# A change to a kernel

A Trainium2 kernel in Tile for eight cores. Each change is traced through the code before it is run; then its result is given, and at the end why.

## The inputs

From the reference program:

~~~python
D_MODEL = 1024
BATCH = 1
SEQ = 1024
DEPTH = 1
CHUNK = 64
MEM_TOKENS = 256
SSM_WIDTH = D_MODEL // 2
SSM_GROUP_CH = 16
SSM_GROUPS = SSM_WIDTH // SSM_GROUP_CH
SSM_STATE = 64
FOX_WIDTH = D_MODEL - SSM_WIDTH
FOX_HEAD_DIM = 64
FOX_HEADS = FOX_WIDTH // FOX_HEAD_DIM
Q_BLOCK = 128
IN_PROJ_COLS = SSM_WIDTH + 3 * FOX_WIDTH + FOX_HEADS
XA_HEADS = 4
XA_HEAD_DIM = D_MODEL // XA_HEADS
FFN_HIDDEN = int(math.ceil(8 * D_MODEL / 3 / 256) * 256)
RMS_EPS = 1e-6
NEG_INF = -1e30
DT_MIN = 1e-3
DT_MAX = 1e-1
kernel_name = "hybrid_s5_fox_memxattn_block"
~~~

The reference program's inputs, by name, type and shape, before any split over the cores:

~~~text
x: bfloat16 [1, 1024, 1024]
mem: bfloat16 [1, 256, 1024]
mix_pre_g: bfloat16 [1024]
w_in: bfloat16 [1024, 2056]
ssm_a_re: bfloat16 [32, 64]
ssm_a_im: bfloat16 [32, 64]
ssm_log_dt: bfloat16 [32]
ssm_b_re: bfloat16 [32, 64, 16]
ssm_b_im: bfloat16 [32, 64, 16]
ssm_c_re: bfloat16 [32, 16, 64]
ssm_c_im: bfloat16 [32, 16, 64]
ssm_d: bfloat16 [512]
ssm_glu_w: bfloat16 [512, 512]
ssm_glu_b: bfloat16 [512]
fox_f_bias: bfloat16 [8]
ssm_out_g: bfloat16 [512]
fox_out_g: bfloat16 [512]
w_out: bfloat16 [1024, 1024]
mix_post_g: bfloat16 [1024]
xa_pre_g: bfloat16 [1024]
mem_g: bfloat16 [1024]
xa_wq: bfloat16 [1024, 1024]
xa_wkv: bfloat16 [1024, 2048]
xa_wo: bfloat16 [1024, 1024]
xa_post_g: bfloat16 [1024]
ffn_pre_g: bfloat16 [1024]
w_gate: bfloat16 [1024, 2816]
w_up: bfloat16 [1024, 2816]
w_down: bfloat16 [2816, 1024]
ffn_post_g: bfloat16 [1024]
~~~

## The kernel

This version passes the check below. Parts that the changes do not touch are left out, as marked.

~~~python
import math
from contextlib import ExitStack
import concourse.bass as bass
import concourse.tile as tile
from concourse import mybir
BF = mybir.dt.bfloat16
FH = mybir.dt.float16
F32 = mybir.dt.float32
ALU = mybir.AluOpType
ACT = mybir.ActivationFunctionType
AX = mybir.AxisListType
P = 128
TWO_PI = 6.2831845
MAGIC = 12582912.0
EPS = 1e-6
NCORES = 8
HID = 2816
def input_shard_spec():
    eight = ("core_a", "core_b", "hbm")
    four = ("core_a", "core_b")
    return {
        "mem": (None, "hbm", None),
# ... lines 23 to 34 left out
def bc(ap, axis, n):
    u = ap.unsqueeze(axis)
    shape = list(u.shape)
    shape[axis] = n
    return u.broadcast_to(shape)
def kernel(tc: tile.TileContext, ins: dict, outs: list) -> None:
    nc = tc.nc
    with nc.allow_non_contiguous_dma(reason="small parameter loads"):
        _body(tc, ins, outs)
def _body(tc, ins, outs):
    nc = tc.nc
    V, S, G, T, Y = nc.vector, nc.scalar, nc.gpsimd, nc.tensor, nc.sync
# ... lines 47 to 49 left out
    with ctx:
        per = ctx.enter_context(tc.sbuf_pool(name="per", bufs=1))
        ps = ctx.enter_context(tc.psum_pool(name="ps", bufs=1))
        def bank(shape, dt=F32, name="bk"):
            return ps.tile(shape, dt, name=name, tag="s", bufs=3)
        def mbank(shape, dt=F32, name="mb"):
            return ps.tile(shape, dt, name=name, tag="m", bufs=1)
        def wide(shape, dt=F32, name="wd"):
            return ps.tile(shape, dt, name=name, tag="w", bufs=2)
        pidS = S.partition_id()
        pidY = Y.partition_id()
        ident = per.tile([P, P], BF, name="ident")
        idh = per.tile([P, P], FH, name="idh")
        wo_all = per.tile([P, 8, 1024], BF, name="wo_all", tag="wout")
        wos = wo_all[:, 0:4]
        wof = wo_all[:, 4:8]
        glw = per.tile([64, 8, 512], BF, name="glw", tag="glw")
        mn_all = per.tile([P, 8, 2048], FH, name="mn_all", tag="mnall")
        gt = per.tile([64, 8, P], FH, name="gt")
        fx = per.tile([P, 8, 64], FH, name="fx")
        xown = per.tile([P, 1024], BF, name="xown")
        g_mpost = per.tile([P, 1024], BF, name="g_mpost")
        g_xpost = per.tile([P, 1024], BF, name="g_xpost")
        g_fpost = per.tile([P, 1024], BF, name="g_fpost")
        gains = per.tile([P, 32], F32, name="gains")
        gmem, gxa, gffn = gains[:, 0:8], gains[:, 8:16], gains[:, 16:24]
        gso, gfo = gains[:, 24:28], gains[:, 28:32]
        glb = per.tile([1, 512], BF, name="glb")
        ones = per.tile([P, P], BF, name="ones")
        mhalf = per.tile([P, 8], F32, name="mhalf")
# ... lines 80 to 82 left out
        xp = early_stack.enter_context(tc.sbuf_pool(name="xp", bufs=1))
        wr = ea.tile([P, 8, 4, 64], BF, name="wr", tag="rot")
        wf = ea.tile([P, 8, 1], BF, name="wf")
        gmn = ea.tile([8, P], BF, name="gmn")
        gn = ea.tile([32, P], BF, name="gn")
        par = ea.tile([64, 136], BF, name="par")
        c_b = ea.tile([64, 2, 64], BF, name="c_b")
        row = ea.tile([1, 4], BF, name="row")
        row2 = ea.tile([1, 65], BF, name="row2")
# ... lines 92 to 94 left out
        for i in range(4):
            xq.append(xp.tile([P, 2, 1024], BF, name=f"x{i}", offset=i * 4096))
        def load_x(i):
            Y.dma_start(out=xq[i][:],
                        in_=x[0, i * 256:(i + 1) * 256, :].rearrange("(t p) c -> p t c", p=P))
        def load_w(b):
            S.dma_start(out=wr[:, :, b], in_=win[:, :, bass.ds(pidS * 64 + b * 512, 64)])
        def rstd_of(dst, ssq, n, eps):
            w = ssq.shape[1]
            tmp = per.tile([P, w], F32, name="ms", tag="ms", bufs=4)
            G.tensor_scalar(out=tmp[:], in0=ssq, scalar1=1.0 / n, scalar2=eps,
                            op0=ALU.mult, op1=ALU.add)
            G.tensor_tensor(out=dst, in0=tmp[:], in1=mhalf[:, 0:w], op=ALU.pow)
        def rstd_of2(dst, sa, sb, eps):
            tmp = per.tile([P, 1], F32, name="ms1", tag="ms", bufs=4)
            G.tensor_scalar(out=tmp[:], in0=sa, scalar1=sb, scalar2=eps,
                            op0=ALU.add, op1=ALU.add)
            G.tensor_tensor(out=dst, in0=tmp[:], in1=mhalf[:, 0:1], op=ALU.pow)
        def early(shape, dt, name, **kw):
            return ea.tile(shape, dt, name=name, **kw)
        def t2k(name):
            return ea.tile([P, 512], F32, name=name, tag="t2k", bufs=4)
        def frac_neg(dst, src, tmp):
            V.tensor_scalar(out=tmp, in0=src, scalar1=MAGIC, scalar2=None, op0=ALU.add)
            V.scalar_tensor_tensor(out=dst, in0=tmp, scalar=MAGIC, in1=src,
                                   op0=ALU.subtract, op1=ALU.subtract)
# ... lines 121 to 133 left out
        S.dma_start(out=wf[:], in_=win[:, :, bass.ds(pidS + 2048, 1)])
        xt = [xq[i // 2][:, i % 2] for i in range(8)]
        G.memset(ident[:], 0.0)
        G.affine_select(out=ident[:], in_=ident[:], compare_op=ALU.not_equal, fill=1.0,
                        base=0, pattern=[[-1, P]], channel_multiplier=1)
        G.dma_start(out=row[:], in_=ins["ssm_log_dt"][:].unsqueeze(0))
        G.dma_start(out=par[:, 0:4], in_=ins["ssm_a_re"].rearrange("g n -> n g"))
        G.dma_start(out=par[:, 4:8], in_=ins["ssm_a_im"].rearrange("g n -> n g"))
        G.dma_start(out=par[:, 8:72].rearrange("p (g j) -> p g j", g=4),
                    in_=ins["ssm_b_re"].rearrange("g n j -> n g j"))
        G.dma_start(out=par[:, 72:136].rearrange("p (g j) -> p g j", g=4),
                    in_=ins["ssm_b_im"].rearrange("g n j -> n g j"))
        G.dma_start(out=c_b[:, 0], in_=ins["ssm_c_re"].rearrange("g i n -> (g i) n"))
        G.dma_start(out=c_b[:, 1], in_=ins["ssm_c_im"].rearrange("g i n -> (g i) n"))
# ... lines 148 to 154 left out
        xT = xp.tile([P, 8, 1024], BF, name="xT", offset=16384)
# ... lines 156 to 160 left out
        fN = early([P, 8], F32, "fN")
# ... lines 162 to 169 left out
        o8 = early([P, 8], F32, "o8")
        kc = early([P, 8, 5], FH, "kc")
# ... lines 172 to 183 left out
        V.tensor_scalar(out=dph2[:], in0=dph[:], scalar1=0.25, scalar2=None, op0=ALU.add)
        V.tensor_scalar(out=scl[:], in0=sgn[:], scalar1=-TWO_PI, scalar2=None, op0=ALU.mult)
        V.tensor_scalar(out=scl2[:], in0=sgn[:], scalar1=TWO_PI, scalar2=None, op0=ALU.mult)
        V.tensor_copy(out=idh[:], in_=ident[:])
        V.tensor_copy(out=idf[:], in_=ident[:])
        V.tensor_copy(out=idd[:], in_=bc(ident[0:64, 0:64], 1, 2))
# ... lines 190 to 193 left out
        gp = early([P, 4, 16, 16], BF, "gp")
        cm2 = early([P, 4, 8, 16], BF, "cm2")
# ... lines 196 to 199 left out
        tri = early([P, P], F32, "tri")
        onf = early([P, P], F32, "onf")
# ... lines 202 to 212 left out
        mem = early([P, 1024], BF, "mem")
# ... lines 214 to 231 left out
        HC = [(i * 512, min(512, HID - i * 512)) for i in range(6)]
        wud = ins["w_up"].rearrange("(k p) c -> p k c", p=P)
        wg0 = per.tile([P, 8, 512], BF, name="wg0")
        wu0 = per.tile([P, 8, 512], BF, name="wu0")
# ... lines 236 to 245 left out
        def square_x(tt):
            sq = per.tile([P, 1024], BF, name="sq", tag="sqj", bufs=2)
            S.activation(out=sq[:], in_=xt[tt], func=ACT.Square, accum_out=ssx[:, tt:tt + 1])
        def xpose(tt):
            tp = bank([P, 8, P], BF, "tp")
            for k in range(8):
                T.transpose(out=tp[:, k], in_=xt[tt][:, k * 128:(k + 1) * 128], identity=ident[:])
            return tp
        def xevac(tt, tp):
            V.tensor_copy(out=xT[:, :, tt * 128:(tt + 1) * 128], in_=tp[:])
        pab = [wide([P, 2, 512], F32, "pab") for _ in range(2)]
        def passA(g):
            for k in range(8):
                T.matmul(out=pab[g][:, 0], lhsT=wAh[:, k], rhs=xT[:, k, g * 512:g * 512 + 512],
                         start=k == 0, stop=k == 7)
        def passB(g):
            for k in range(8):
                T.matmul(out=pab[g][0:64, 1], lhsT=wBh[:, k], rhs=xT[:, k, g * 512:g * 512 + 512],
                         start=k == 0, stop=k == 7)
        def passV(g):
            pv = bank([P, 4, 65], F32, "pv")
            for j in range(4):
                tt = 4 * g + j
                for k in range(8):
                    T.matmul(out=pv[:, j], lhsT=xT[:, k, tt * 128:(tt + 1) * 128],
                             rhs=wVh[:, k], start=k == 0, stop=k == 7)
            return pv
        def stats_x(g):
            gs = slice(4 * g, 4 * g + 4)
            rstd_of(rsx[:, gs], ssx[:, gs], 1024, EPS)
        def rows_x(g):
            rbp = bank([P, 512], F32, "rbp")
            for j in range(4):
                T.matmul(out=rbp[:, j * 128:(j + 1) * 128], lhsT=bc(rsx[:, 4 * g + j], 1, P),
                         rhs=idf[:], start=True, stop=True)
            S.copy(out=rB[:, g], in_=rbp[:])
        def evac_u(g):
            V.tensor_tensor(out=uT[64:128, g * 512:g * 512 + 512], in0=pab[g][64:128, 0],
                            in1=rB[64:128, g], op=ALU.mult)
        def evac_q(g):
            V.tensor_tensor(out=qa[0:64, g * 512:g * 512 + 512], in0=pab[g][0:64, 0],
                            in1=rB[0:64, g], op=ALU.mult)
        def evac_k(g):
            V.tensor_tensor(out=ka[0:64, g * 512:g * 512 + 512], in0=pab[g][0:64, 1],
                            in1=rB[0:64, g], op=ALU.mult)
        def evac_f(g, pv):
            gs = slice(4 * g, 4 * g + 4)
            V.tensor_tensor(out=fN[:, gs], in0=pv[:, :, 64], in1=rsx[:, gs], op=ALU.mult)
        def evac_v(g, pv):
            gs = slice(4 * g, 4 * g + 4)
            V.tensor_tensor(out=vN[:, gs, 0:64], in0=pv[:, :, 0:64], in1=bc(rsx[:, gs], 2, 64),
                            op=ALU.mult)
        junk = early([P, 1], F32, "junk")
        def preload(func):
            S.activation(out=junk[:], in_=hpi[:], func=func)
        def warm(n):
            wp = mbank([P, 512], F32, "wp")
            for _ in range(n):
                T.matmul(out=wp[:], lhsT=ones[:], rhs=bc(ones[:], 1, 4), start=True, stop=True)
        def evac_vs(g, pv):
            for j in range(4):
                S.activation(out=vN[:, 4 * g + j, 0:64], in_=pv[:, j, 0:64], func=ACT.Copy,
                             scale=rsx[:, 4 * g + j:4 * g + j + 1])
# ... lines 309 to 316 left out
        T.transpose(out=gps[:], in_=gmn[:], identity=ident[0:8, 0:8])
        V.tensor_copy(out=gmix[:], in_=gps[:])
# ... lines 319 to 321 left out
        V.scalar_tensor_tensor(out=wAh[:, :, 0:64], in0=wr[:, :, 1], scalar=0.125,
                               in1=bc(gmix[:], 2, 64), op0=ALU.mult, op1=ALU.mult)
        xevac(2, tp2)
        V.tensor_tensor(out=wAh[:, :, 64:128], in0=wr[:, :, 0], in1=bc(gmix[:], 2, 64), op=ALU.mult)
        xevac(3, tp3)
        stats_x(0)
        G.tensor_tensor(out=wBh[:], in0=wr[:, :, 2], in1=bc(gmix[:], 2, 64), op=ALU.mult)
        G.tensor_tensor(out=wVh[:, :, 0:64], in0=wr[:, :, 3], in1=bc(gmix[:], 2, 64), op=ALU.mult)
        G.tensor_tensor(out=wVh[:, :, 64:65], in0=wf[:], in1=bc(gmix[:], 2, 1), op=ALU.mult)
        passA(0)
        pp = mbank([P, 140], F32, "pp")
        T.matmul(out=pp[:, 0:136], lhsT=idd[:].rearrange("p h n -> p (h n)"), rhs=par[:],
                 start=True, stop=True)
        T.matmul(out=pp[:, 136:140], lhsT=ones[0:1], rhs=row[:], start=True, stop=True)
        prm = early([P, 140], F32, "prm")
        V.tensor_copy(out=prm[:], in_=pp[:])
        are, aim = prm[:, 0:4], prm[:, 4:8]
# ... lines 339 to 348 left out
        NA = 4 * 9
# ... lines 350 to 354 left out
        rot = early([P, 2, 512], F32, "rot", tag="rot")
# ... lines 356 to 360 left out
        S.activation(out=dtt[:], in_=ldt, func=ACT.Exp)
        rows_x(0)
        passB(0)
        G.tensor_tensor(out=den[:], in0=are, in1=are, op=ALU.mult)
        G.tensor_tensor(out=w4[:], in0=aim, in1=aim, op=ALU.mult)
        G.tensor_tensor(out=den[:], in0=den[:], in1=w4[:], op=ALU.add)
        V.tensor_mul(out=lam[:], in0=are, in1=dtt[:])
        V.scalar_tensor_tensor(out=th[:], in0=aim, scalar=1.0 / (2 * math.pi), in1=dtt[:],
                               op0=ALU.mult, op1=ALU.mult)
        V.tensor_tensor(out=rk3, in0=bc(lam[:], 2, 9), in1=bc(kk[:], 1, 4), op=ALU.mult)
        S.activation(out=rk[:], in_=rk[:], func=ACT.Exp)
# ... lines 372 to 376 left out
        V.tensor_scalar(out=ph8[:], in0=thn[:], scalar1=-8.0, scalar2=None, op0=ALU.mult)
        V.tensor_scalar(out=th[:], in0=thn[:], scalar1=-1.0, scalar2=None, op0=ALU.mult)
        V.tensor_scalar(out=tmp4[:], in0=ph8[:], scalar1=MAGIC, scalar2=None, op0=ALU.add)
        V.tensor_tensor(out=a0, in0=bc(th[:], 2, 9), in1=bc(kk[:], 1, 4), op=ALU.mult)
        V.scalar_tensor_tensor(out=phr[:], in0=tmp4[:], scalar=MAGIC, in1=ph8[:],
                               op0=ALU.subtract, op1=ALU.subtract)
        G.tensor_tensor(out=rot[:, 1].rearrange("p (g c) -> p g c", g=4), in0=bc(phr[:], 2, P),
                        in1=bc(ch[:], 1, 4), op=ALU.mult)
        V.tensor_scalar(out=a1, in0=a0, scalar1=dph[:, 0:1], scalar2=None, op0=ALU.add)
        V.tensor_scalar(out=a0, in0=a0, scalar1=dph2[:, 0:1], scalar2=None, op0=ALU.add)
        V.tensor_scalar(out=arg[:, 2 * NA:2 * NA + 4], in0=th[:], scalar1=0.25, scalar2=None,
                        op0=ALU.add)
        V.tensor_copy(out=arg[:, 2 * NA + 4:2 * NA + 8], in_=th[:])
# ... lines 390 to 393 left out
        T.matmul(out=gdp[:], lhsT=ones[0:1], rhs=row2[:], start=True, stop=True)
        prd = early([P, 65], F32, "prd")
        V.tensor_copy(out=prd[:], in_=gdp[:])
        d_b, fb = prd[:, 0:64], prd[:, 64:65]
        nfb = early([P, 1], F32, "nfb")
        V.tensor_scalar(out=nfb[:], in0=fb, scalar1=-1.0, scalar2=None, op0=ALU.mult)
        gtp = mbank([P, 32], BF, "gtp")
        T.transpose(out=gtp[:], in_=gn[:], identity=ident[0:32, 0:32])
        V.tensor_copy(out=gains[:], in_=gtp[:])
# ... lines 403 to 406 left out
        stats_x(1)
        rtm = t2k("rtm")
        rfr = t2k("rfr")
        rab = t2k("rab")
        V.tensor_scalar(out=rtm[:], in0=rot[:, 1], scalar1=MAGIC, scalar2=None, op0=ALU.add)
        evac_u(0)
        V.scalar_tensor_tensor(out=rfr[:], in0=rtm[:], scalar=MAGIC, in1=rot[:, 1],
                               op0=ALU.subtract, op1=ALU.subtract)
        pv0 = passV(0)
        evac_f(0, pv0)
        S.activation(out=sc[:], in_=sc[:], func=ACT.Sin, scale=-TWO_PI)
        passA(1)
        rows_x(1)
        G.tensor_copy(out=cdup[:], in_=bc(c_b[:], 2, 2))
        cT = early([P, 2, 64], F32, "cT")
        cps = mbank([P, 2, 64], BF, "cps")
        for ri in range(2):
            T.transpose(out=cps[:, ri], in_=cdup[:, ri].rearrange("p h n -> p (h n)"),
                        identity=ident[0:64, 0:64])
        S.copy(out=cT[:], in_=cps[:])
        S.activation(out=rab[:], in_=rfr[:], func=ACT.Abs)
        S.activation(out=rot[:, 1], in_=rfr[:], func=ACT.Sin, scale=scl2[:, 0:1])
        S.activation(out=rot[:, 0], in_=rab[:], func=ACT.Sin, scale=-TWO_PI, bias=hpi[:, 0:1])
        preload(ACT.Softplus)
        evac_vs(0, pv0)
        t1 = early([P, 4, 9], F32, "t1")
        t2 = early([P, 4, 9], F32, "t2")
        abr = early([P, 4], F32, "abr")
# ... lines 435 to 439 left out
        for g in range(4):
            G.tensor_copy(out=pin[64:128, g, 7], in_=ident[64:128, 64 + g * 16:80 + g * 16])
        V.reciprocal(out=den[:], in_=den[:])
        V.tensor_mul(out=abr[:], in0=rk3[:, :, 1], in1=sc[:, 2 * NA:2 * NA + 4])
        V.tensor_mul(out=abi[:], in0=rk3[:, :, 1], in1=sc[:, 2 * NA + 4:2 * NA + 8])
        V.tensor_scalar(out=den[:], in0=den[:], scalar1=sgn[:, 0:1], scalar2=None, op0=ALU.mult)
# ... lines 446 to 466 left out
        evac_u(1)
        hh = t2k("hh")
        hu = t2k("hu")
        hh4 = hh[:].rearrange("p (g k j) -> p g k j", g=4, k=8)
        hu4 = hu[:].rearrange("p (g k j) -> p g k j", g=4, k=8)
        hb = early([P, 4, P], BF, "hb")
        G.tensor_tensor(out=hu4, in0=bc(bbi[:], 2, 8), in1=bc(t2[:, :, 0:8], 3, 16), op=ALU.mult)
        V.tensor_tensor(out=hh4, in0=bc(bbr[:], 2, 8), in1=bc(t1[:, :, 0:8], 3, 16), op=ALU.mult)
        cre = bc(cT[:, 0].rearrange("p (g i) -> p g i", g=4), 2, 9)
        cim = bc(cT[:, 1].rearrange("p (g i) -> p g i", g=4), 2, 9)
# ... lines 477 to 480 left out
        G.tensor_tensor(out=gb[:], in0=cim, in1=bc(t2[:], 3, 16), op=ALU.mult)
        dec = early([P, 4, P], F32, "dec")
        G.tensor_copy(out=dec[:], in_=bc(rk3[:, :, 8], 2, P))
        G.memset(dec[:, :, 0:1], 0.0)
        pv1 = passV(1)
# ... lines 486 to 491 left out
        for g in range(4):
            pf = pin[64:128, g].rearrange("p b j -> p (b j)")
            for k in range(8):
                T.matmul(out=us_ps[:, g], lhsT=pf[:, (7 - k) * 16:(7 - k) * 16 + 128],
                         rhs=u8[:, 7 - k], start=k == 0, stop=k == 7)
        us = early([P, 4, P], FH, "us")
        lf = early([P, 8], F32, "lf")
        li = early([P, 8], F32, "li")
        hps = mbank([P, 4, P], BF, "hps")
        for g in range(4):
            T.transpose(out=hps[:, g], in_=hb[:, g], identity=ident[:])
        bm = early([P, 4, 192], BF, "bm")
        V.tensor_sub(out=gp[:, :, 7:16], in0=ga[:], in1=gb[:])
        S.copy(out=us[:], in_=us_ps[:])
        S.activation(out=lf[:], in_=fN[:], func=ACT.Softplus, scale=-1.0, bias=nfb[:, 0:1])
        V.tensor_copy(out=bm[:, :, 0:128], in_=hps[:])
        S.copy(out=bm[:, :, 128:192], in_=hps[:, :, 0:64])
        ssm_ = early([P, 1], F32, "ssm_")
        rsm = early([P, 1], F32, "rsm")
        sq = per.tile([P, 1024], BF, name="sq", tag="sqj", bufs=2)
        S.activation(out=sq[:], in_=mem[:], func=ACT.Square, accum_out=ssm_[:])
        preload(ACT.Gelu_apprx_tanh)
        rstd_of(rsm[:], ssm_[:], 1024, EPS)
        evac_vs(1, pv1)
        memT = xp.tile([P, 8, P], FH, name="memT", offset=4096)
        mtp = mbank([P, 8, P], BF, "mtp")
        for k in range(8):
            T.transpose(out=mtp[:, k], in_=mem[:, k * 128:(k + 1) * 128], identity=ident[:])
        for k in range(8):
            S.activation(out=memT[:, k], in_=mtp[:, k], func=ACT.Copy, scale=gmem[:, k:k + 1])
        wqT = xp.tile([P, 2, 1024], FH, name="wqT", offset=0)
        def wq_t(dt):
            wtp = mbank([P, 8, P], BF, "wtp")
            for k in range(8):
                T.transpose(out=wtp[:, k], in_=wq[:, k, dt * 128:(dt + 1) * 128], identity=ident[:])
            S.copy(out=wqT[:, dt].rearrange("p (k q) -> p k q", k=8), in_=wtp[:])
        w0 = bank([P, 512], F32, "w0")
        w1 = bank([P, 512], F32, "w1")
        for g in range(4):
            T.matmul(out=w0[:, g * 128:(g + 1) * 128], lhsT=bm[:, g, 0:128], rhs=us[:, g],
                     start=True, stop=True)
        for g in range(4):
            T.matmul(out=w1[:, g * 128:(g + 1) * 128], lhsT=bm[:, g, 64:192], rhs=us[:, g],
                     start=True, stop=True)
        V.tensor_tensor_scan(out=li[:], data0=o8[:], data1=lf[:], initial=0.0, op0=ALU.mult,
                             op1=ALU.add)
        V.tensor_sub(out=li[:], in0=li[:], in1=lf[:])
        G.memset(onf[:], 1.0)
        G.memset(tri[:], 1.0)
        G.affine_select(out=tri[:], in_=tri[:], compare_op=ALU.is_ge, fill=0.0, base=0,
                        pattern=[[1, P]], channel_multiplier=-1)
        cps2 = mbank([P, 8], F32, "cps2")
        T.matmul(out=cps2[:], lhsT=tri[:], rhs=lf[:], start=True, stop=False)
        T.matmul(out=cps2[:], lhsT=onf[:], rhs=li[:], start=False, stop=True)
        G.tensor_tensor(out=gc[:, :, 1:9], in0=cre[:, :, 1:9], in1=bc(t2[:, :, 1:9], 3, 16), op=ALU.mult)
        G.tensor_tensor(out=gd[:, :, 1:9], in0=cim[:, :, 1:9], in1=bc(t1[:, :, 1:9], 3, 16), op=ALU.mult)
        G.tensor_tensor(out=gc[:, :, 1:9], in0=gc[:, :, 1:9], in1=gd[:, :, 1:9], op=ALU.add)
        G.tensor_scalar(out=cm2[:], in0=gc[:, :, 1:9], scalar1=scl[:, 0:1],
                        scalar2=1.0 / TWO_PI, op0=ALU.mult, op1=ALU.mult)
        dg = early([P, 4, P], BF, "dg")
        G.tensor_tensor(out=dg[:].rearrange("p g (t i) -> p g t i", t=8), in0=bc(adiag[:], 1, 4),
                        in1=bc(d_b.rearrange("p (g i) -> p g i", g=4), 2, 8), op=ALU.mult)
        wq_t(0)
        z0 = t2k("z0")
        z1 = t2k("z1")
        zz = t2k("zz")
        nc0 = early([P, 8], F32, "nc0")
        V.tensor_tensor(out=z0[:], in0=w0[:], in1=rot[:, 0], op=ALU.mult)
        V.tensor_scalar(out=nc0[:], in0=cps2[:], scalar1=1.0 / 32, scalar2=None, op0=ALU.mult)
        V.tensor_tensor(out=z1[:], in0=w1[:], in1=rot[:, 1], op=ALU.mult)
        V.tensor_copy(out=kc[:, :, 2], in_=nc0[:])
        V.tensor_add(out=z0[:], in0=z0[:], in1=z1[:])
        V.tensor_sub(out=nc0[:], in0=nc0[:], in1=kc[:, :, 2])
        V.tensor_tensor_scan(out=zz[:], data0=dec[:].rearrange("p g c -> p (g c)"), data1=z0[:],
                             initial=0.0, op0=ALU.mult, op1=ALU.add)
        V.tensor_copy(out=kc[:, :, 3], in_=nc0[:])
        V.tensor_sub(out=nc0[:], in0=nc0[:], in1=kc[:, :, 3])
        zc = early([P, 4, P], BF, "zc")
        zs = early([P, 4, P], BF, "zs")
        V.tensor_tensor(out=zc[:].rearrange("p g c -> p (g c)"), in0=zz[:], in1=rot[:, 0], op=ALU.mult)
        V.tensor_copy(out=kc[:, :, 4], in_=nc0[:])
        V.tensor_tensor(out=zs[:].rearrange("p g c -> p (g c)"), in0=zz[:], in1=rot[:, 1], op=ALU.mult)
        evac_q(0)
        evac_k(0)
        tz = bank([P, 4, P], F32, "tz")
        for g in range(4):
            exf = ex[:, g].rearrange("p b j -> p (b j)")
            gpf = gp[:, g].rearrange("p b i -> p (b i)")
            for k in range(8):
                T.matmul(out=tz[:, g], lhsT=exf[:, (7 - k) * 16:(7 - k) * 16 + 128],
                         rhs=gpf[:, k * 16:k * 16 + 128], start=k == 0, stop=False)
            T.matmul(out=tz[:, g], lhsT=ident[:], rhs=dg[:, g], start=False, stop=True)
        passB(1)
        tzs = early([P, 4, P], BF, "tzs")
        S.copy(out=tzs[:], in_=tz[:])
        kp = [bank([P, 512], F32, "kp") for _ in range(2)]
        for hf in range(2):
            for j in range(4):
                T.matmul(out=kp[hf][64:69, j * 128:(j + 1) * 128], lhsT=kc[:, 4 * hf + j],
                         rhs=idh[:], start=True, stop=True)
        G.memset(mq[:], 0.0)
        G.affine_select(out=mq[:], in_=mq[:], compare_op=ALU.is_ge, fill=-1e30, base=0,
                        pattern=[[-1, P]], channel_multiplier=1)
        G.memset(pot[:], 0.0)
        G.tensor_copy(out=pot[:, :, 3], in_=ident[:].rearrange("p (t i) -> p t i", t=8))
        G.memset(mk[:], 0.0)
        G.affine_select(out=mk[:], in_=mk[:], compare_op=ALU.is_ge, fill=-1e30, base=0,
                        pattern=[[1, P]], channel_multiplier=-1)
        S.copy(out=ka[64:69, 0:512], in_=kp[0][64:69])
        yps = bank([P, 4, P], F32, "yps")
        for g in range(4):
            T.matmul(out=yps[:, g], lhsT=tzs[:, g], rhs=us[:, g], start=True, stop=False)
            T.matmul(out=yps[:, g, 1:128], lhsT=gp[:, g, 8:16].rearrange("p b i -> p (b i)"),
                     rhs=zc[:, g, 0:127], start=False, stop=False)
            T.matmul(out=yps[:, g, 1:128], lhsT=cm2[:, g].rearrange("p b i -> p (b i)"),
                     rhs=zs[:, g, 0:127], start=False, stop=True)
        wq_t(1)
        ygl = early([P, 4, P], FH, "ygl")
        S.activation(out=ygl[:], in_=yps[:], func=ACT.Gelu_apprx_tanh)
        preload(ACT.Exp)
        S.copy(out=ka[64:69, 512:1024], in_=kp[1][64:69])
        mx = early([P, 8], F32, "mx")
        fsend = xp.tile([P, 8, 64], FH, name="fsend", offset=30720)
        rs8 = early([P, 8], F32, "rs8")
        pts = {}
        def smax(qt):
            n = (qt + 1) * 128
            sm = wide([P, 1024], F32, "sm") if qt >= 4 else bank([P, 512], F32, "sm")
            for c0 in range(0, n, 512):
                cn = min(512, n - c0)
                last = c0 + cn == n
                T.matmul(out=sm[:, c0:c0 + cn], lhsT=qa[:, qt * 128:(qt + 1) * 128],
                         rhs=ka[:, c0:c0 + cn], start=True, stop=not last)
                if last:
                    T.matmul(out=sm[:, n - 128:n], lhsT=ident[:], rhs=mq[:], start=False,
                             stop=True)
            V.reduce_max(out=mx[:, qt:qt + 1], in_=sm[:, 0:n], axis=AX.X)
        def qrows(hf):
            hs = slice(4 * hf, 4 * hf + 4)
            V.tensor_scalar(out=qc[:, hs, 0], in0=mx[:, hs], scalar1=-1.0 / 32, scalar2=None, op0=ALU.mult)
            V.scalar_tensor_tensor(out=qc[:, hs, 1], in0=mx[:, hs], scalar=-1.0 / 32, in1=qc[:, hs, 0],
                                   op0=ALU.mult, op1=ALU.subtract)
            qp = bank([P, 512], F32, "qp")
            for j in range(4):
                T.matmul(out=qp[64:69, j * 128:(j + 1) * 128], lhsT=qc[:, 4 * hf + j],
                         rhs=idh[:], start=True, stop=True)
            S.copy(out=qa[64:69, hf * 512:hf * 512 + 512], in_=qp[64:69])
        def scores(hf, kt):
            q0 = max(kt * 128, hf * 512)
            n = hf * 512 + 512 - q0
            diag = kt * 128 >= hf * 512
            st = bank([P, 512], F32, "st")
            T.matmul(out=st[:, 0:n], lhsT=ka[:, kt * 128:(kt + 1) * 128],
                     rhs=qa[:, q0:q0 + n], start=True, stop=not diag)
            if diag:
                T.matmul(out=st[:, 0:128], lhsT=ident[:], rhs=mk[:], start=False, stop=True)
            pt = xp.tile([P, 512], FH, name=f"pt{hf}_{kt}", offset=16384 + 1024 * (4 * hf + kt))
            S.activation(out=pt[:, 512 - n:512], in_=st[:, 0:n], func=ACT.Exp)
            pts[hf, kt] = pt
        def values(hf):
            hs = slice(4 * hf, 4 * hf + 4)
            ov = bank([P, 4, 65], F32, "ov")
            for j in range(4):
                qt = 4 * hf + j
                for kt in range(qt + 1):
                    T.matmul(out=ov[:, j], lhsT=pts[hf, kt][:, j * 128:(j + 1) * 128],
                             rhs=vN[:, kt], start=kt == 0, stop=kt == qt)
            V.reciprocal(out=rs8[:, hs], in_=ov[:, :, 64])
            V.tensor_tensor(out=fsend[:, hs], in0=ov[:, :, 0:64], in1=bc(rs8[:, hs], 2, 64),
                            op=ALU.mult)
        smax(0)
        smax(1)
        evac_k(1)
        evac_q(1)
        smax(2)
        smax(3)
        qrows(0)
        gT = xp.tile([64, 1024], FH, name="gT", offset=28672)
        g8 = gT[:].rearrange("p (c t) -> p t c", t=8)
        go = []
        for hf in range(2):
            go.append(bank([P, 4, P], F32, "go"))
            for tl in range(4):
                t = hf * 4 + tl
                pf = pot[:, t].rearrange("p b i -> p (b i)")
                for g in range(4):
                    T.matmul(out=go[hf][0:64, tl], lhsT=pf[:, (3 - g) * 16:(3 - g) * 16 + 64],
                             rhs=ygl[:, g], start=g == 0, stop=g == 3)
            S.copy(out=g8[:, 4 * hf:4 * hf + 4], in_=go[hf][0:64])
        cc.remote_dma_broadcast_einops(gt[:], gT[:], remote_sem=sem_gt,
                                       rearrange="R p (S t) -> S p R t")
        smax(4)
        scores(0, 0)
        scores(0, 1)
        smax(5)
        scores(0, 2)
        scores(0, 3)
        smax(6)
        rbm = mbank([P, P], F32, "rbm")
        T.matmul(out=rbm[:], lhsT=bc(rsm[:, 0], 1, P), rhs=idf[:], start=True, stop=True)
        rBm = early([P, P], F32, "rBm")
        S.copy(out=rBm[:], in_=rbm[:])
        kvp = mbank([P, 4, P], F32, "kvp")
        for i, w in enumerate((wk, wv)):
            for dt in range(2):
                for k in range(8):
                    T.matmul(out=kvp[:, 2 * i + dt], lhsT=w[:, k, dt * 128:(dt + 1) * 128],
                             rhs=memT[:, k], start=k == 0, stop=k == 7)
        kvT = xp.tile([P, 4, P], FH, name="kvT", offset=6144)
        V.tensor_tensor(out=kvT[:, 0:2], in0=kvp[:, 0:2], in1=bc(rBm[:], 1, 2), op=ALU.mult)
        S.copy(out=kvT[:, 2:4], in_=kvp[:, 2:4])
        smax(7)
        qrows(1)
        values(0)
        mn = xp.tile([P, 2048], FH, name="mn", offset=8192)
        for hf in range(2):
            mp = mbank([P, 4, P], F32, "mp")
            for j in range(4):
                k = 4 * hf + j
# ... lines 711 to 713 left out
            for j in range(4):
                k = 4 * hf + j
                S.activation(out=mn[:, k * 128:(k + 1) * 128], in_=mp[:, j], func=ACT.Copy,
                             scale=gxa[:, k:k + 1])
        for kt in range(8):
            scores(1, kt)
        for hf in range(2):
            np_ = mbank([P, 512], F32, "np_")
            for dt in range(2):
                T.matmul(out=np_[:], lhsT=kvT[:, 2 + dt], rhs=wo[:, dt, hf * 512:hf * 512 + 512],
                         start=dt == 0, stop=dt == 1)
            S.activation(out=mn[:, 1024 + hf * 512:1536 + hf * 512], in_=np_[:], func=ACT.Copy,
                         scale=rsm[:, 0:1])
        values(1)
        cc.remote_dma_broadcast_einops(fx[:], fsend[:], remote_sem=sem_fx,
                                       rearrange="R p S c -> S p R c")
        cc.remote_dma_broadcast_einops(mn_all[:], mn[:], remote_sem=sem_mn, repeat="R p c -> S p R c")
# ... lines 731 to 735 left out
        early_stack.close()
        ph = ctx.enter_context(tc.sbuf_pool(name="ph", bufs=1, reuse_waits="tile"))
        la = ctx.enter_context(tc.sbuf_pool(name="late", bufs=1, reuse_waits="tile"))
        off = 0
        for i, (c0, cn) in list(enumerate(HC))[1:]:
            for lst, src, nm in ((wgc, wgd, "wg"), (wuc, wud, "wu")):
                t = la.tile([P, 8, cn], BF, name=f"{nm}{i}", offset=off)
# ... lines 743 to 745 left out
        wdd = ins["w_down"].rearrange("(k p) c -> p k c", p=P)
        def wd(kt):
            if kt < 8:
                return wd0[:, kt]
            return wd1[:, kt - 8] if kt < 12 else wd2[:, kt - 12]
        two = per.tile([1, P], BF, name="two")
        V.memset(two[:], 1.0)
        st2 = ph.tile([P, 2], F32, name="st2")
        rr2 = ph.tile([P, 2], F32, name="rr2")
# ... lines 755 to 762 left out
        sg = ph.tile([P, 512], BF, name="sg")
        S.activation(out=sg[:], in_=glp[:], func=ACT.Tanh, scale=0.5)
        ys = ph.tile([P, 512], FH, name="ys")
# ... lines 766 to 770 left out
        fT = ph.tile([P, 4, P], FH, name="fT")
        V.tensor_tensor(out=fT[:], in0=ftp[:], in1=bc(gfo, 2, P), op=ALU.mult)
        sq = per.tile([P, 1024], BF, name="sq", tag="sqj", bufs=2)
# ... lines 774 to 783 left out
        ysT = ph.tile([P, 4, P], FH, name="ysT")
        V.tensor_tensor(out=ysT[:], in0=ytp[:], in1=bc(gso, 2, P), op=ALU.mult)
        sq = per.tile([P, 1024], BF, name="sq", tag="sqj", bufs=2)
        S.activation(out=sq[:, 0:512], in_=ys[:], func=ACT.Square, accum_out=st2[:, 0:1])
        rstd_of(rr2[:, 0:1], st2[:, 0:1], 512, 4 * EPS)
        zA = ph.tile([P, 1024], F32, name="zA")
# ... lines 790 to 797 left out
        rst = ph.tile([P, 8], F32, name="rst")
        ss = ph.tile([P, 16], F32, name="ss")
        sidx = [0]
        def postnorm(zsrc, res, gpost, name, out_dt=FH):
            i = sidx[0]
            sidx[0] += 1
            zg = ph.tile([P, 1024], F32, name="zg", tag="zg", bufs=1)
            for hf in range(2):
                sl = slice(hf * 512, hf * 512 + 512)
                z = zsrc(hf)
                sq = per.tile([P, 1024], BF, name="sq", tag="sqj", bufs=2)
# ... lines 809 to 812 left out
            xn = ph.tile([P, 1024], out_dt, name=name, tag=name)
# ... lines 814 to 817 left out
            return xn
        def z1(hf):
            sl = slice(hf * 512, hf * 512 + 512)
            V.scalar_tensor_tensor(out=zA[:, sl], in0=pA[:, sl], scalar=rr2[:, 0:1], in1=zA[:, sl],
                                   op0=ALU.mult, op1=ALU.add)
            return zA[:, sl]
        x1 = postnorm(z1, xown, g_mpost, "x1")
        def pre_transpose(xn, gain, name):
            i = sidx[0]
            sidx[0] += 1
            hT = ph.tile([P, 8, P], FH, name=name, tag="hT", bufs=1)
            for hf in range(2):
# ... lines 830 to 839 left out
                sq = per.tile([P, 1024], BF, name="sq", tag="sqj", bufs=2)
# ... lines 841 to 845 left out
        scp = ph.tile([P, 1], F32, name="scp")
        V.tensor_scalar(out=scp[:], in0=rs_h2, scalar1=1.0 / 16.0, scalar2=None, op0=ALU.mult)
        scn = ph.tile([P, 1], F32, name="scn")
# ... lines 849 to 851 left out
        mxa = ph.tile([P, 4], F32, name="mxa")
        bia = ph.tile([P, 4], F32, name="bia")
        sma = ph.tile([P, 4], F32, name="sma")
        rca = ph.tile([P, 4], F32, name="rca")
        pa_ = ph.tile([P, 1024], FH, name="pa_")
        pxT = ph.tile([P, 8, P], FH, name="pxT")
# ... lines 858 to 886 left out
        def z2(hf):
            return ox[:, hf * 512:hf * 512 + 512]
        x2 = postnorm(z2, x1, g_xpost, "x2")
        wd0 = per.tile([P, 8, 1024], BF, name="wd0", tag="wout")
        Y.dma_start(out=wd0[:], in_=wdd[:, 0:8])
        wd1 = per.tile([P, 4, 1024], BF, name="wd1", tag="glw")
        Y.dma_start(out=wd1[:], in_=wdd[:, 8:12])
        wd2 = per.tile([P, 10, 1024], BF, name="wd2", tag="mnall")
# ... lines 895 to 899 left out
        def down(i, c0, cn, hidT):
            for j in range(cn // 128):
                kt = c0 // 128 + j
                for hf in range(2):
                    T.matmul(out=dn[:, hf * 512:hf * 512 + 512], lhsT=hidT[:, j],
                             rhs=wd(kt)[:, hf * 512:hf * 512 + 512], start=kt == 0, stop=kt == 21)
        for i, (c0, cn) in enumerate(HC):
# ... lines 907 to 914 left out
            sl_ = ph.tile([P, 512], BF, name="sl_", tag="sl_", bufs=2)
            S.activation(out=sl_[:, 0:cn], in_=gp_[:, 0:cn], func=ACT.Silu, scale=rs_h3)
            hid = ph.tile([P, 512], BF, name="hid", tag="hid", bufs=2)
# ... lines 918 to 924 left out
            hidT = ph.tile([P, 4, P], BF, name="hidT", tag="hidT", bufs=2)
# ... lines 926 to 928 left out
        def z3(hf):
            return dn[:, hf * 512:hf * 512 + 512]
        x3 = postnorm(z3, x2, g_fpost, "x3", BF)
        ga = la.tile([P, 8, 1024], BF, name="ga_out", offset=0)
# ... lines 933 to 940 left out
~~~

## The check

Each version is built for the chip and then run in the instruction-level simulator with its race detector on. The run must end, and the outputs must be finite and agree with the reference within bounds. A version can fail by a data race, a semaphore race, a deadlock, NaN or inf, wrong values, a read of memory that it has not written, or a refusal by the build. The simulator fills memory that was never written with NaN and refuses most reads of bytes that still belong to an earlier tile. Tile gives a tile its slot at its first write; tiles of one tag take their slots in the order in which the code first writes them, while other ready work may be reordered; a deadlock over slots is found when the kernel is built.

## Change 1, to the kernel above

~~~diff
--- before.py
+++ after.py
@@ -415,6 +415,7 @@
         pv0 = passV(0)
         evac_f(0, pv0)
         S.activation(out=sc[:], in_=sc[:], func=ACT.Sin, scale=-TWO_PI)
+        evac_vs(0, pv0)
         passA(1)
         rows_x(1)
         G.tensor_copy(out=cdup[:], in_=bc(c_b[:], 2, 2))
@@ -427,8 +428,6 @@
         S.activation(out=rab[:], in_=rfr[:], func=ACT.Abs)
         S.activation(out=rot[:, 1], in_=rfr[:], func=ACT.Sin, scale=scl2[:, 0:1])
         S.activation(out=rot[:, 0], in_=rab[:], func=ACT.Sin, scale=-TWO_PI, bias=hpi[:, 0:1])
-        preload(ACT.Softplus)
-        evac_vs(0, pv0)
         t1 = early([P, 4, 9], F32, "t1")
         t2 = early([P, 4, 9], F32, "t2")
         abr = early([P, 4], F32, "abr")
@@ -470,6 +469,10 @@
         hh4 = hh[:].rearrange("p (g k j) -> p g k j", g=4, k=8)
         hu4 = hu[:].rearrange("p (g k j) -> p g k j", g=4, k=8)
         hb = early([P, 4, P], BF, "hb")
+        G.memset(onf[:], 1.0)
+        G.memset(tri[:], 1.0)
+        G.affine_select(out=tri[:], in_=tri[:], compare_op=ALU.is_ge, fill=0.0, base=0,
+                        pattern=[[1, P]], channel_multiplier=-1)
         G.tensor_tensor(out=hu4, in0=bc(bbi[:], 2, 8), in1=bc(t2[:, :, 0:8], 3, 16), op=ALU.mult)
         V.tensor_tensor(out=hh4, in0=bc(bbr[:], 2, 8), in1=bc(t1[:, :, 0:8], 3, 16), op=ALU.mult)
         cre = bc(cT[:, 0].rearrange("p (g i) -> p g i", g=4), 2, 9)
@@ -502,23 +505,12 @@
             T.transpose(out=hps[:, g], in_=hb[:, g], identity=ident[:])
         bm = early([P, 4, 192], BF, "bm")
         V.tensor_sub(out=gp[:, :, 7:16], in0=ga[:], in1=gb[:])
+        evac_vs(1, pv1)
         S.copy(out=us[:], in_=us_ps[:])
-        S.activation(out=lf[:], in_=fN[:], func=ACT.Softplus, scale=-1.0, bias=nfb[:, 0:1])
         V.tensor_copy(out=bm[:, :, 0:128], in_=hps[:])
         S.copy(out=bm[:, :, 128:192], in_=hps[:, :, 0:64])
-        ssm_ = early([P, 1], F32, "ssm_")
-        rsm = early([P, 1], F32, "rsm")
-        sq = per.tile([P, 1024], BF, name="sq", tag="sqj", bufs=2)
-        S.activation(out=sq[:], in_=mem[:], func=ACT.Square, accum_out=ssm_[:])
+        S.activation(out=lf[:], in_=fN[:], func=ACT.Softplus, scale=-1.0, bias=nfb[:, 0:1])
         preload(ACT.Gelu_apprx_tanh)
-        rstd_of(rsm[:], ssm_[:], 1024, EPS)
-        evac_vs(1, pv1)
-        memT = xp.tile([P, 8, P], FH, name="memT", offset=4096)
-        mtp = mbank([P, 8, P], BF, "mtp")
-        for k in range(8):
-            T.transpose(out=mtp[:, k], in_=mem[:, k * 128:(k + 1) * 128], identity=ident[:])
-        for k in range(8):
-            S.activation(out=memT[:, k], in_=mtp[:, k], func=ACT.Copy, scale=gmem[:, k:k + 1])
         wqT = xp.tile([P, 2, 1024], FH, name="wqT", offset=0)
         def wq_t(dt):
             wtp = mbank([P, 8, P], BF, "wtp")
@@ -533,16 +525,6 @@
         for g in range(4):
             T.matmul(out=w1[:, g * 128:(g + 1) * 128], lhsT=bm[:, g, 64:192], rhs=us[:, g],
                      start=True, stop=True)
-        V.tensor_tensor_scan(out=li[:], data0=o8[:], data1=lf[:], initial=0.0, op0=ALU.mult,
-                             op1=ALU.add)
-        V.tensor_sub(out=li[:], in0=li[:], in1=lf[:])
-        G.memset(onf[:], 1.0)
-        G.memset(tri[:], 1.0)
-        G.affine_select(out=tri[:], in_=tri[:], compare_op=ALU.is_ge, fill=0.0, base=0,
-                        pattern=[[1, P]], channel_multiplier=-1)
-        cps2 = mbank([P, 8], F32, "cps2")
-        T.matmul(out=cps2[:], lhsT=tri[:], rhs=lf[:], start=True, stop=False)
-        T.matmul(out=cps2[:], lhsT=onf[:], rhs=li[:], start=False, stop=True)
         G.tensor_tensor(out=gc[:, :, 1:9], in0=cre[:, :, 1:9], in1=bc(t2[:, :, 1:9], 3, 16), op=ALU.mult)
         G.tensor_tensor(out=gd[:, :, 1:9], in0=cim[:, :, 1:9], in1=bc(t1[:, :, 1:9], 3, 16), op=ALU.mult)
         G.tensor_tensor(out=gc[:, :, 1:9], in0=gc[:, :, 1:9], in1=gd[:, :, 1:9], op=ALU.add)
@@ -551,28 +533,6 @@
         dg = early([P, 4, P], BF, "dg")
         G.tensor_tensor(out=dg[:].rearrange("p g (t i) -> p g t i", t=8), in0=bc(adiag[:], 1, 4),
                         in1=bc(d_b.rearrange("p (g i) -> p g i", g=4), 2, 8), op=ALU.mult)
-        wq_t(0)
-        z0 = t2k("z0")
-        z1 = t2k("z1")
-        zz = t2k("zz")
-        nc0 = early([P, 8], F32, "nc0")
-        V.tensor_tensor(out=z0[:], in0=w0[:], in1=rot[:, 0], op=ALU.mult)
-        V.tensor_scalar(out=nc0[:], in0=cps2[:], scalar1=1.0 / 32, scalar2=None, op0=ALU.mult)
-        V.tensor_tensor(out=z1[:], in0=w1[:], in1=rot[:, 1], op=ALU.mult)
-        V.tensor_copy(out=kc[:, :, 2], in_=nc0[:])
-        V.tensor_add(out=z0[:], in0=z0[:], in1=z1[:])
-        V.tensor_sub(out=nc0[:], in0=nc0[:], in1=kc[:, :, 2])
-        V.tensor_tensor_scan(out=zz[:], data0=dec[:].rearrange("p g c -> p (g c)"), data1=z0[:],
-                             initial=0.0, op0=ALU.mult, op1=ALU.add)
-        V.tensor_copy(out=kc[:, :, 3], in_=nc0[:])
-        V.tensor_sub(out=nc0[:], in0=nc0[:], in1=kc[:, :, 3])
-        zc = early([P, 4, P], BF, "zc")
-        zs = early([P, 4, P], BF, "zs")
-        V.tensor_tensor(out=zc[:].rearrange("p g c -> p (g c)"), in0=zz[:], in1=rot[:, 0], op=ALU.mult)
-        V.tensor_copy(out=kc[:, :, 4], in_=nc0[:])
-        V.tensor_tensor(out=zs[:].rearrange("p g c -> p (g c)"), in0=zz[:], in1=rot[:, 1], op=ALU.mult)
-        evac_q(0)
-        evac_k(0)
         tz = bank([P, 4, P], F32, "tz")
         for g in range(4):
             exf = ex[:, g].rearrange("p b j -> p (b j)")
@@ -581,7 +541,40 @@
                 T.matmul(out=tz[:, g], lhsT=exf[:, (7 - k) * 16:(7 - k) * 16 + 128],
                          rhs=gpf[:, k * 16:k * 16 + 128], start=k == 0, stop=False)
             T.matmul(out=tz[:, g], lhsT=ident[:], rhs=dg[:, g], start=False, stop=True)
+        cps2 = bank([P, 8], F32, "cps2")
+        T.matmul(out=cps2[:], lhsT=tri[:], rhs=lf[:], start=True, stop=False)
+        T.matmul(out=cps2[:], lhsT=onf[:], rhs=li[:], start=False, stop=True)
         passB(1)
+        memT = xp.tile([P, 8, P], FH, name="memT", offset=4096)
+        mtp = mbank([P, 8, P], BF, "mtp")
+        for k in range(8):
+            T.transpose(out=mtp[:, k], in_=mem[:, k * 128:(k + 1) * 128], identity=ident[:])
+        z0 = t2k("z0")
+        z1 = t2k("z1")
+        zz = t2k("zz")
+        nc0 = early([P, 8], F32, "nc0")
+        V.tensor_tensor(out=z0[:], in0=w0[:], in1=rot[:, 0], op=ALU.mult)
+        V.tensor_tensor(out=z1[:], in0=w1[:], in1=rot[:, 1], op=ALU.mult)
+        V.tensor_add(out=z0[:], in0=z0[:], in1=z1[:])
+        V.tensor_tensor_scan(out=li[:], data0=o8[:], data1=lf[:], initial=0.0, op0=ALU.mult,
+                             op1=ALU.add)
+        V.tensor_sub(out=li[:], in0=li[:], in1=lf[:])
+        V.tensor_tensor_scan(out=zz[:], data0=dec[:].rearrange("p g c -> p (g c)"), data1=z0[:],
+                             initial=0.0, op0=ALU.mult, op1=ALU.add)
+        zc = early([P, 4, P], BF, "zc")
+        zs = early([P, 4, P], BF, "zs")
+        V.tensor_tensor(out=zc[:].rearrange("p g c -> p (g c)"), in0=zz[:], in1=rot[:, 0], op=ALU.mult)
+        V.tensor_scalar(out=nc0[:], in0=cps2[:], scalar1=1.0 / 32, scalar2=None, op0=ALU.mult)
+        V.tensor_tensor(out=zs[:].rearrange("p g c -> p (g c)"), in0=zz[:], in1=rot[:, 1], op=ALU.mult)
+        V.tensor_copy(out=kc[:, :, 2], in_=nc0[:])
+        V.tensor_sub(out=nc0[:], in0=nc0[:], in1=kc[:, :, 2])
+        evac_q(0)
+        V.tensor_copy(out=kc[:, :, 3], in_=nc0[:])
+        V.tensor_sub(out=nc0[:], in0=nc0[:], in1=kc[:, :, 3])
+        V.tensor_copy(out=kc[:, :, 4], in_=nc0[:])
+        evac_k(0)
+        evac_k(1)
+        evac_q(1)
         tzs = early([P, 4, P], BF, "tzs")
         S.copy(out=tzs[:], in_=tz[:])
         kp = [bank([P, 512], F32, "kp") for _ in range(2)]
@@ -598,25 +591,28 @@
         G.affine_select(out=mk[:], in_=mk[:], compare_op=ALU.is_ge, fill=-1e30, base=0,
                         pattern=[[1, P]], channel_multiplier=-1)
         S.copy(out=ka[64:69, 0:512], in_=kp[0][64:69])
-        yps = bank([P, 4, P], F32, "yps")
-        for g in range(4):
-            T.matmul(out=yps[:, g], lhsT=tzs[:, g], rhs=us[:, g], start=True, stop=False)
-            T.matmul(out=yps[:, g, 1:128], lhsT=gp[:, g, 8:16].rearrange("p b i -> p (b i)"),
-                     rhs=zc[:, g, 0:127], start=False, stop=False)
-            T.matmul(out=yps[:, g, 1:128], lhsT=cm2[:, g].rearrange("p b i -> p (b i)"),
-                     rhs=zs[:, g, 0:127], start=False, stop=True)
-        wq_t(1)
-        ygl = early([P, 4, P], FH, "ygl")
-        S.activation(out=ygl[:], in_=yps[:], func=ACT.Gelu_apprx_tanh)
-        preload(ACT.Exp)
         S.copy(out=ka[64:69, 512:1024], in_=kp[1][64:69])
+        ssm_ = early([P, 1], F32, "ssm_")
+        rsm = early([P, 1], F32, "rsm")
+        sq = per.tile([P, 1024], BF, name="sq", tag="sqj", bufs=2)
+        S.activation(out=sq[:], in_=mem[:], func=ACT.Square, accum_out=ssm_[:])
+        rstd_of(rsm[:], ssm_[:], 1024, EPS)
+        for k in range(8):
+            S.activation(out=memT[:, k], in_=mtp[:, k], func=ACT.Copy, scale=gmem[:, k:k + 1])
         mx = early([P, 8], F32, "mx")
         fsend = xp.tile([P, 8, 64], FH, name="fsend", offset=30720)
         rs8 = early([P, 8], F32, "rs8")
         pts = {}
+        sm0 = []
         def smax(qt):
             n = (qt + 1) * 128
-            sm = wide([P, 1024], F32, "sm") if qt >= 4 else bank([P, 512], F32, "sm")
+            if qt >= 4:
+                sm = wide([P, 1024], F32, "sm")
+            elif qt == 1:
+                sm = sm0[0][:, 128:512]
+            else:
+                sm = bank([P, 512], F32, "sm")
+                sm0.append(sm)
             for c0 in range(0, n, 512):
                 cn = min(512, n - c0)
                 last = c0 + cn == n
@@ -659,38 +655,49 @@
             V.reciprocal(out=rs8[:, hs], in_=ov[:, :, 64])
             V.tensor_tensor(out=fsend[:, hs], in0=ov[:, :, 0:64], in1=bc(rs8[:, hs], 2, 64),
                             op=ALU.mult)
+        yps = bank([P, 4, P], F32, "yps")
+        for g in range(4):
+            T.matmul(out=yps[:, g], lhsT=tzs[:, g], rhs=us[:, g], start=True, stop=False)
+            T.matmul(out=yps[:, g, 1:128], lhsT=gp[:, g, 8:16].rearrange("p b i -> p (b i)"),
+                     rhs=zc[:, g, 0:127], start=False, stop=False)
+            T.matmul(out=yps[:, g, 1:128], lhsT=cm2[:, g].rearrange("p b i -> p (b i)"),
+                     rhs=zs[:, g, 0:127], start=False, stop=True)
+        ygl = early([P, 4, P], FH, "ygl")
+        S.activation(out=ygl[:], in_=yps[:], func=ACT.Gelu_apprx_tanh)
+        preload(ACT.Exp)
         smax(0)
         smax(1)
-        evac_k(1)
-        evac_q(1)
         smax(2)
         smax(3)
-        qrows(0)
         gT = xp.tile([64, 1024], FH, name="gT", offset=28672)
         g8 = gT[:].rearrange("p (c t) -> p t c", t=8)
-        go = []
-        for hf in range(2):
-            go.append(bank([P, 4, P], F32, "go"))
-            for tl in range(4):
-                t = hf * 4 + tl
+        go = wide([P, 8, P], F32, "go")
+        def unselect(hf):
+            for t in range(4 * hf, 4 * hf + 4):
                 pf = pot[:, t].rearrange("p b i -> p (b i)")
                 for g in range(4):
-                    T.matmul(out=go[hf][0:64, tl], lhsT=pf[:, (3 - g) * 16:(3 - g) * 16 + 64],
+                    T.matmul(out=go[0:64, t], lhsT=pf[:, (3 - g) * 16:(3 - g) * 16 + 64],
                              rhs=ygl[:, g], start=g == 0, stop=g == 3)
-            S.copy(out=g8[:, 4 * hf:4 * hf + 4], in_=go[hf][0:64])
+            S.copy(out=g8[:, 4 * hf:4 * hf + 4], in_=go[0:64, 4 * hf:4 * hf + 4])
+        unselect(0)
+        qrows(0)
+        smax(4)
+        unselect(1)
         cc.remote_dma_broadcast_einops(gt[:], gT[:], remote_sem=sem_gt,
                                        rearrange="R p (S t) -> S p R t")
-        smax(4)
         scores(0, 0)
         scores(0, 1)
         smax(5)
         scores(0, 2)
         scores(0, 3)
         smax(6)
+        wq_t(0)
+        smax(7)
         rbm = mbank([P, P], F32, "rbm")
         T.matmul(out=rbm[:], lhsT=bc(rsm[:, 0], 1, P), rhs=idf[:], start=True, stop=True)
         rBm = early([P, P], F32, "rBm")
         S.copy(out=rBm[:], in_=rbm[:])
+        wq_t(1)
         kvp = mbank([P, 4, P], F32, "kvp")
         for i, w in enumerate((wk, wv)):
             for dt in range(2):
@@ -700,9 +707,10 @@
         kvT = xp.tile([P, 4, P], FH, name="kvT", offset=6144)
         V.tensor_tensor(out=kvT[:, 0:2], in0=kvp[:, 0:2], in1=bc(rBm[:], 1, 2), op=ALU.mult)
         S.copy(out=kvT[:, 2:4], in_=kvp[:, 2:4])
-        smax(7)
         qrows(1)
         values(0)
+        for kt in range(8):
+            scores(1, kt)
         mn = xp.tile([P, 2048], FH, name="mn", offset=8192)
         for hf in range(2):
             mp = mbank([P, 4, P], F32, "mp")
@@ -715,8 +723,7 @@
                 k = 4 * hf + j
                 S.activation(out=mn[:, k * 128:(k + 1) * 128], in_=mp[:, j], func=ACT.Copy,
                              scale=gxa[:, k:k + 1])
-        for kt in range(8):
-            scores(1, kt)
+        values(1)
         for hf in range(2):
             np_ = mbank([P, 512], F32, "np_")
             for dt in range(2):
@@ -724,7 +731,6 @@
                          start=dt == 0, stop=dt == 1)
             S.activation(out=mn[:, 1024 + hf * 512:1536 + hf * 512], in_=np_[:], func=ACT.Copy,
                          scale=rsm[:, 0:1])
-        values(1)
         cc.remote_dma_broadcast_einops(fx[:], fsend[:], remote_sem=sem_fx,
                                        rearrange="R p S c -> S p R c")
         cc.remote_dma_broadcast_einops(mn_all[:], mn[:], remote_sem=sem_mn, repeat="R p c -> S p R c")
~~~

### Trace

1. The diff, hunk by hunk.
 - `evac_vs(0, pv0)` moves up behind the first Sin; `preload(ACT.Softplus)` goes. Touches `vN`, `pv0`, `rsx`.
 - `onf` and `tri` fills move up, before the `hu4` product on G.
 - `evac_vs(1, pv1)` moves up; the Softplus into `lf` follows the `bm` copies; `ssm_`/`rsm`/`sq` and `memT`/`mtp` leave this place.
 - The `li` scan and subtraction and the `cps2` matmuls are removed from behind `w1`.
 - `wq_t(0)`, the `z0`..`zs`/`nc0`/`kc` block, `evac_q(0)` and `evac_k(0)` are removed.
 - `cps2` becomes `bank` (tag "s") after `tz`; after `passB(1)` come the `mtp` transposes, the V block including the `li` scan, and all q/k evacuations.
 - `yps`, `ygl` and `wq_t(1)` leave; the `mem` square, `rsm` and `memT` scaling arrive.
 - `smax(1)` uses a slice of the `smax(0)` tile; `sm0` is new.
 - `yps`/`ygl` reappear before `smax(0)`; `go` becomes one `wide` tile, used through `unselect`.
 - `wq_t(0)`, `smax(7)` and `wq_t(1)` are placed around `rbm`.
 - `scores(1, kt)` and `values(1)` move earlier relative to `mn`.

2. First evacuation of v. `evac_vs(0, pv0)` reads `pv[:, j, 0:64]` and `rsx[:, 0:4]`. `pv0 = passV(0)` is written just above, and `stats_x(0)` wrote `rsx[:, 0:4]` long before. `evac_f(0, pv0)` reads column 64 on V and this reads columns 0..63 on S, in one bank. The Trainium skill (PSUM page) says a ScalarE read beside a VectorE read of one bank and quadrant collides; Tile serialises same-bank pairs of two engines within a tensor, so the pair is ordered. The removed `preload` only wrote `junk`, a table warm-up.

3. `tri` and `onf`. Both are printed as allocated early with `early([P, P], F32, ...)`. The G fills now come sooner and their only printed readers are the `cps2` matmuls, still later. No conflict here.

4. `lf`. `S.activation(out=lf[:], in_=fN[:], func=ACT.Softplus ...)` needs `fN` from `evac_f(0)`, printed, and from group 1, whose call lies in left-out lines; the old order also had the activation after `passV(1)`. It still precedes the `cps2` matmul that reads `lf`. Good.

5. `cps2` and its operands. The new text is:
`cps2 = bank([P, 8], F32, "cps2")`
`T.matmul(out=cps2[:], lhsT=tri[:], rhs=lf[:], start=True, stop=False)`
`T.matmul(out=cps2[:], lhsT=onf[:], rhs=li[:], start=False, stop=True)`
Question: who writes `li[:]` before the second matmul? The tile is created by `li = early([P, 8], F32, "li")` after the `us` allocation. All lines from there to this matmul are printed: `hps` transposes, `bm`, `gp`, `evac_vs(1)`, `us`, `lf`, `w0`/`w1`, the G products, `dg`, `tz`. None has `out=li`. The one writer, `V.tensor_tensor_scan(out=li[:], data0=o8[:], data1=lf[:] ...)`, now stands after `passB(1)`, the `mtp` transposes, and the `z0`/`z1` products.

6. Can scheduling put the scan first? Tile derives dependences from the traced order: the matmul's read is recorded first, the scan's write later. That is a write-after-read edge, making the scan wait for the matmul, never the reverse. So reordering cannot repair it. Before the change, scan and `V.tensor_sub(out=li[:] ...)` both stood before the matmul, giving a read-after-write edge. On every schedule the matmul now reads a 128 x 8 fp32 operand, 32 bytes per partition, that nobody has written. Tile gives a slot only at the first write, so at this read `li` does not even own bytes.

7. Is it a deadlock first? Tag "s" has 3 slots. `w0`, `w1`, `tz` take three; `cps2` is the fourth and needs one of them released, as `w0` is by `V.tensor_tensor(out=z0[:], in0=w0[:] ...)`. That V instruction needs `w0`'s matmuls and `rot`, not `cps2`, and precedes the `nc0` read of `cps2` on V. `kp[0]` then takes `w1`'s slot after `z1`, and `kp[1]` the slot freed by `tzs`'s copy or by `nc0`. The V order `z0`, `z1`, add, `li` scan has no edge back to something behind it. No printed slot cycle.

8. The moved `mem` path. `mtp` is the mbank tile after `hps`; `hps` is released by the two `bm` copies. `memT` at 4096 holds 8*128*2 = 2048 bytes, to 6144, below `kvT` at 6144; its writes now come later, before `kvp`. `rsm` is written by `rstd_of` before the `rbm` matmul. The next mbank tiles are `wtp`, `rbm`, `wtp`, `kvp` in order, each evacuated before the next. `wqT`'s consumer is in the left-out lines 711 to 713, after both `wq_t` calls.

9. q/k evacuation. `evac_k(1)` and `evac_q(1)` read `pab[1]`; `passA(1)` and `passB(1)` precede. All four now precede `go`, so both wide slots are releasable.

10. `smax` slice. `smax(0)`: n = 128, columns 0..127, appended as `sm0[0]`. `smax(1)`: n = 256, `sm0[0][:, 128:512]`, so parent columns 128..383; the mask matmul hits its columns 128..255, parent 256..383. Does its `start=True` hurt `smax(0)`? The Trainium skill's PSUM page says it clears bits over the whole bank, not data; `smax(0)`'s group is already closed, so its data survives for `reduce_max`. `smax(2)` and `smax(3)` take fresh tiles. `smax(4)` and up use `wide`.

11. `go`. [P, 8, 128] fp32 is 4096 bytes, two banks, as `pab` is. `unselect(0)` writes t = 0..3 in bank 0, `unselect(1)` t = 4..7 in bank 1; each 128-column group closes before the next starts. `smax(4)` takes the second wide slot, `smax(5)` waits until one of the two is released, `go` by its S copies or `smax(4)`'s tile by its `reduce_max`, all traced before it. The broadcast of `gT` follows both copies.

12. Scores and values. pt tiles run from 16384 to 16384 + 1024*12 = 28672, up to `gT` at 28672, with `fsend` at 30720. `qrows(1)` follows `smax(7)`; `scores(1, kt)` follow `qrows(1)`; `values(1)` follows all eight. `fsend` is complete before its broadcast. These hold.

13. Weighing. The moves around PSUM close. One fault stands and is certain on every schedule: the second `cps2` matmul reads `li` before its only writer. The value would flow into `nc0`, `kc` and the scores, and NaN fill could show there, but the checker meets the read of unwritten, slotless memory itself first. Forecast: failure by a read of memory never written; a refusal at build over the slotless tile or NaN downstream are the lesser alternatives.

Verdict before the run: it reads memory that it has not written, or goes out of bounds (chance of passing: 2 in 100).

### Result

The version read memory that it had not written, or went out of bounds.

~~~text
concourse.bass_interp.WorkerFailure: Worker process crashed during simulation: 1 (exit code 1), 2 (exit code 1), 3 (exit code 1), 4 (exit code 1), 5 (exit code 1), 6 (exit code 1), 7 (exit code 1), 8 (exit code 1)
Worker 1 raised RuntimeError: Attempt to read data for sbuf tensor li_650 (id: 131) accessed memory that's uninitialized
(The other workers' errors are in this exception's `raised`, and on stderr.)
~~~

## Trying a fix

Steps 5 and 6 found this fault. The message's `li_650` is the tile `li` of `lhsT=onf[:], rhs=li[:]`, read before its only writer, and all eight workers crashed. A repair must put the scan and the subtraction before that read. Placing them ahead of `cps2` keeps the new TensorE and bank order.

~~~diff
--- before.py
+++ after.py
@@ -542,4 +542,7 @@
                          rhs=gpf[:, k * 16:k * 16 + 128], start=k == 0, stop=False)
             T.matmul(out=tz[:, g], lhsT=ident[:], rhs=dg[:, g], start=False, stop=True)
+        V.tensor_tensor_scan(out=li[:], data0=o8[:], data1=lf[:], initial=0.0, op0=ALU.mult,
+                             op1=ALU.add)
+        V.tensor_sub(out=li[:], in0=li[:], in1=lf[:])
         cps2 = bank([P, 8], F32, "cps2")
         T.matmul(out=cps2[:], lhsT=tri[:], rhs=lf[:], start=True, stop=False)
@@ -557,7 +560,4 @@
         V.tensor_tensor(out=z1[:], in0=w1[:], in1=rot[:, 1], op=ALU.mult)
         V.tensor_add(out=z0[:], in0=z0[:], in1=z1[:])
-        V.tensor_tensor_scan(out=li[:], data0=o8[:], data1=lf[:], initial=0.0, op0=ALU.mult,
-                             op1=ALU.add)
-        V.tensor_sub(out=li[:], in0=li[:], in1=lf[:])
         V.tensor_tensor_scan(out=zz[:], data0=dec[:].rearrange("p g c -> p (g c)"), data1=z0[:],
                              initial=0.0, op0=ALU.mult, op1=ALU.add)
~~~

The scan needs only `o8` and `lf`, both written earlier, so the matmul now has a write to wait for. The scan takes no PSUM slot and waits for nothing behind `cps2`; `z0` still frees the slot of `w0`, so no slot cycle appears. The remaining risk is a second fault hidden by the crash: the sliced `sm` tile, the shared wide `go`, or a tile in left-out lines. The printed orders there hold, so passing is likely. Chance of passing: 85 in 100.

The patched version passed the check.

The pass confirms that `li` is written before the `cps2` matmul reads it; the patched version was not run on a chip. The patch cures the fault. "its only writer" is false: `V.tensor_sub(out=li[:], ...)` writes `li` too. That `o8` is "written earlier" rests on left-out lines. Given up is `z0` and `z1` ahead of the scan on V; by the traced order the `cps2` group could move below the subtraction instead.

## Why change 1 failed

The deciding rule comes from the language description: Tile takes read-after-write and write-after-read dependences from the access history in traced order. Before the change, scan and subtraction stood ahead of the matmul, which gave the read-after-write edge.

A run on a chip would give wrong values too, by inference, since none was made: the matmul would take whatever bytes lay there as the per-partition prefix offsets, and these pass through `nc0` into `kc` and so into the attention scores.

The trace in hindsight. The forecast before the run of change 1 was right. Steps 5 and 6 decided it.

Step 5's "The one writer" and step 13's "its only writer" are false: `V.tensor_sub(out=li[:], ...)` writes `li` too, but it also stands below the matmul, so the verdict does not change.

Step 4 rested on left-out lines for the group 1 write of `fN`, and step 8 on left-out lines for the reader of `wqT`. The first result settles step 7's doubt: the build produced a program that the simulator ran, so no slot deadlock came first. It also settles step 13's alternatives, a build refusal or NaN downstream. The patched version passed with the other moves of the change in place, so the fault in `li` hid no second one that the check reports.

To carry over. When a block that reads or writes a tile is moved in a Tile kernel, check that every write whose value a read needs still stands above that read in the code, because dependences follow traced order and a write placed below becomes a write-after-read.
